# A change to a kernel

A Trainium2 kernel in Tile for eight cores. Each change is traced through the code before it is run; then its result is given, and at the end why.

## The reference

~~~python
import jax, jax.numpy as jnp
from jax import lax
import numpy as np
D_MODEL = 1024
BATCH = 1
SEQ = 512
DEPTH = 1
GRID_W = 64
N_HEADS = 16
HEAD_DIM = D_MODEL // N_HEADS
ATTN_WIDTH = N_HEADS * HEAD_DIM
WIN_ROWS = 8
WIN_COLS = 16
Q_COLS = 16
K_COLS = 32
N_CBLK = GRID_W // Q_COLS
LRU_WIDTH = D_MODEL
LRU_BLOCKS = 16
LRU_BLOCK = LRU_WIDTH // LRU_BLOCKS
LRU_C = 8.0
CONV_W = 4
CONV_LEFT = 2
D_FF = 2816
FFN_RES = 0.5
EPS = 1e-6
IN_WIDTH = 2 * LRU_WIDTH + 3 * ATTN_WIDTH + 2 * D_MODEL
kernel_name = 'hybrid_rglru_natten_macaron_block'
def _rmsnorm(x, g):
    xf = x.astype(jnp.float32)
    y = xf * lax.rsqrt(jnp.mean(xf * xf, axis=-1, keepdims=True) + EPS)
    return (y * g.astype(jnp.float32)).astype(x.dtype)
def _swiglu(h, w_gu, w_down):
    g, u = jnp.split(h @ w_gu, 2, axis=-1)
    return (jax.nn.silu(g) * u) @ w_down
def _centred_dwconv(x, w, b):
    S = x.shape[1]
    xp = jnp.pad(x, ((0, 0), (CONV_LEFT, CONV_W - 1 - CONV_LEFT), (0, 0)))
    y = b
    for k in range(CONV_W):
        y = y + xp[:, k:k + S] * w[k]
    return y
def _lin_combine(left, right):
    a1, b1 = left
    a2, b2 = right
    return a1 * a2, a2 * b1 + b2
def _rglru_scan(xc, w_gates, b_gates, lam):
    B_, S, W = xc.shape
    xb = xc.reshape(B_, S, LRU_BLOCKS, LRU_BLOCK)
    gates = jnp.einsum('bsni,gnio->gbsno', xb, w_gates.astype(jnp.float32)).reshape(2, B_, S, W)
    gates = gates + b_gates.astype(jnp.float32)[:, None, None, :]
    r = jax.nn.sigmoid(gates[0])
    i = jax.nn.sigmoid(gates[1])
    log_a = -LRU_C * r * jax.nn.softplus(-lam.astype(jnp.float32))
    a = jnp.exp(log_a)
    bx = jnp.sqrt(-jnp.expm1(2.0 * log_a)) * (i * xc)
    _, h = lax.associative_scan(_lin_combine, (a, bx), axis=1)
    return h
def _col_tables():
    qc = np.arange(GRID_W).reshape(N_CBLK, Q_COLS)
    kstart = np.clip(np.arange(N_CBLK) * Q_COLS - WIN_COLS // 2, 0, GRID_W - K_COLS)
    kc = kstart[:, None] + np.arange(K_COLS)[None, :]
    cs = np.clip(qc - WIN_COLS // 2, 0, GRID_W - WIN_COLS)
    valid = (kc[:, None, :] >= cs[:, :, None]) & (kc[:, None, :] < cs[:, :, None] + WIN_COLS)
    dc = np.clip(kc[:, None, :] - qc[:, :, None], -(WIN_COLS - 1), WIN_COLS - 1) + WIN_COLS - 1
    return kc, valid, dc
def _neighbourhood_attention(q, k, v, rpb):
    B_, S, H, Dh = q.shape
    rows = S // GRID_W
    kr = min(WIN_ROWS, rows)
    kc, valid, dc = _col_tables()
    kg = k.reshape(B_, rows, GRID_W, H, Dh)[:, :, kc]
    vg = v.reshape(B_, rows, GRID_W, H, Dh)[:, :, kc]
    qg = jnp.moveaxis(q.reshape(B_, rows, N_CBLK, Q_COLS, H, Dh), 1, 0)
    rpb32 = rpb.astype(jnp.float32)
    mask = valid[None, None, :, :, None, :]
    def row_block(args):
        r, q_r = args
        rs = jnp.clip(r - kr // 2, 0, rows - kr)
        k_r = lax.dynamic_slice_in_dim(kg, rs, kr, axis=1)
        v_r = lax.dynamic_slice_in_dim(vg, rs, kr, axis=1)
        s = jnp.einsum('bnqhd,brnkhd->bhnqrk', q_r, k_r, preferred_element_type=jnp.float32)
        dr = rs + jnp.arange(kr) - r + WIN_ROWS - 1
        bias = rpb32[:, dr][:, :, dc]
        s = s + jnp.transpose(bias, (0, 2, 3, 1, 4))[None]
        s = jnp.where(mask, s, -jnp.inf)
        shp = s.shape
        p = jax.nn.softmax(s.reshape(shp[:4] + (kr * K_COLS,)), axis=-1).reshape(shp)
        return jnp.einsum('bhnqrk,brnkhd->bnqhd', p.astype(v.dtype), v_r)
    o = lax.map(row_block, (jnp.arange(rows), qg))
    return jnp.moveaxis(o, 0, 1).reshape(B_, S, H * Dh)
def setup_float32(seed: int = 0) -> dict:
    key = jax.random.key(0)
    ks = jax.random.split(key, 20)
    f32 = jnp.float32
    nrm = lambda k, shape, s: jax.random.normal(k, shape, f32) * s
    u = jax.random.uniform(ks[10], (DEPTH, 2, LRU_WIDTH), f32, minval=0.9, maxval=0.999)
    sg = u ** (1.0 / LRU_C)
    lru_lambda = jnp.log(sg) - jnp.log1p(-sg)
    return {
        'x': jax.random.normal(ks[0], (BATCH, SEQ, D_MODEL), f32),
        'norm_ffn1': 1.0 + nrm(ks[1], (DEPTH, D_MODEL), 0.02),
        'w_ffn1_gu': nrm(ks[2], (DEPTH, D_MODEL, 2 * D_FF), D_MODEL ** -0.5),
        'w_ffn1_down': nrm(ks[3], (DEPTH, D_FF, D_MODEL), D_FF ** -0.5),
        'norm_mix': 1.0 + nrm(ks[4], (DEPTH, D_MODEL), 0.02),
        'w_in': nrm(ks[5], (DEPTH, D_MODEL, IN_WIDTH), D_MODEL ** -0.5),
        'conv_w': nrm(ks[6], (DEPTH, CONV_W, LRU_WIDTH), CONV_W ** -0.5),
        'conv_b': nrm(ks[7], (DEPTH, LRU_WIDTH), 0.01),
        'lru_w_gates': nrm(ks[8], (DEPTH, 2, 2, LRU_BLOCKS, LRU_BLOCK, LRU_BLOCK), LRU_BLOCK ** -0.5),
        'lru_b_gates': nrm(ks[9], (DEPTH, 2, 2, LRU_WIDTH), 0.1),
        'lru_lambda': lru_lambda,
        'q_norm': 1.0 + nrm(ks[11], (DEPTH, HEAD_DIM), 0.02),
        'k_norm': 1.0 + nrm(ks[12], (DEPTH, HEAD_DIM), 0.02),
        'rel_pos_bias': nrm(ks[13], (DEPTH, N_HEADS, 2 * WIN_ROWS - 1, 2 * WIN_COLS - 1), 0.1),
        'w_out': nrm(ks[14], (DEPTH, D_MODEL, D_MODEL), D_MODEL ** -0.5),
        'norm_ffn2': 1.0 + nrm(ks[15], (DEPTH, D_MODEL), 0.02),
        'w_ffn2_gu': nrm(ks[16], (DEPTH, D_MODEL, 2 * D_FF), D_MODEL ** -0.5),
        'w_ffn2_down': nrm(ks[17], (DEPTH, D_FF, D_MODEL), D_FF ** -0.5),
    }
def reference_float32(x, norm_ffn1, w_ffn1_gu, w_ffn1_down, norm_mix, w_in, conv_w, conv_b,
              lru_w_gates, lru_b_gates, lru_lambda, q_norm, k_norm, rel_pos_bias, w_out,
              norm_ffn2, w_ffn2_gu, w_ffn2_down):
    B_, S, _ = x.shape
    splits = list(np.cumsum([LRU_WIDTH, LRU_WIDTH, ATTN_WIDTH, ATTN_WIDTH, ATTN_WIDTH, D_MODEL]))
    for l in range(DEPTH):
        x = x + FFN_RES * _swiglu(_rmsnorm(x, norm_ffn1[l]), w_ffn1_gu[l], w_ffn1_down[l])
        h = _rmsnorm(x, norm_mix[l])
        xr, gr, q, k, v, ga, gb = jnp.split(h @ w_in[l], splits, axis=-1)
        xc = _centred_dwconv(xr, conv_w[l], conv_b[l]).astype(jnp.float32)
        h_fwd = _rglru_scan(xc, lru_w_gates[l, 0], lru_b_gates[l, 0], lru_lambda[l, 0])
        h_bwd = jnp.flip(_rglru_scan(jnp.flip(xc, 1), lru_w_gates[l, 1], lru_b_gates[l, 1],
                                     lru_lambda[l, 1]), 1)
        y_lru = ((h_fwd + h_bwd) * jax.nn.gelu(gr.astype(jnp.float32))).astype(x.dtype)
        q = _rmsnorm(q.reshape(B_, S, N_HEADS, HEAD_DIM), q_norm[l]) * (HEAD_DIM ** -0.5)
        k = _rmsnorm(k.reshape(B_, S, N_HEADS, HEAD_DIM), k_norm[l])
        v = v.reshape(B_, S, N_HEADS, HEAD_DIM)
        y_att = _neighbourhood_attention(q, k, v, rel_pos_bias[l]).astype(x.dtype)
        y = jax.nn.sigmoid(ga) * y_lru + jax.nn.sigmoid(gb) * y_att
        x = x + y @ w_out[l]
        x = x + FFN_RES * _swiglu(_rmsnorm(x, norm_ffn2[l]), w_ffn2_gu[l], w_ffn2_down[l])
    return x
_drawn_inputs = setup_float32
def setup_float32(seed=0):
    import zlib
    import numpy as np
    out = dict(_drawn_inputs(seed))
    spreads = {}
    factors = {'norm_ffn1': 5.866,
     'norm_mix': 6.441,
     'lru_b_gates': 4.611,
     'q_norm': 8.0,
     'k_norm': 8.0,
     'rel_pos_bias': 26.106,
     'norm_ffn2': 24.843,
     'conv_b': 5.657}
    for name, (base, spread) in spreads.items():
        noise = np.random.default_rng([zlib.crc32(name.encode()), seed]).standard_normal(out[name].shape)
        drawn = base * np.exp(spread * noise) if base else spread * noise
        out[name] = __import__('jax').numpy.asarray(drawn.astype(out[name].dtype))
    for name, factor in factors.items():
        out[name] = (out[name] * factor).astype(out[name].dtype)
    return out
def setup_inputs():
    return {k: jnp.asarray(v).astype(jnp.bfloat16) for k, v in setup_float32(0).items()}
def reference(**inputs):
    out = reference_float32(**{k: v.astype(jnp.float32) for k, v in inputs.items()})
    return jax.tree.map(lambda v: v.astype(jnp.bfloat16), out)
~~~

## The kernel

This version passes the check below. Parts that the changes do not touch are left out, as marked.

~~~python
import concourse.bass as bass
import concourse.tile as tile
from concourse import mybir
_AX = ("core_a", "core_b", "hbm")
S = 512
D = 1024
FF = 2816
FFC = FF // 8
NH = 2
W = S // NH
CA = 254
MT = [128, 128, 96]
# ... lines 13 to 16 left out
BF = mybir.dt.bfloat16
# ... lines 18 to 23 left out
SET_RSQ = "abs_reciprocal_sqrt_and_small"
SET_SILU = "silu_and_others"
SET_EXP = "exp_and_others"
SET_LN = "natural_log_exp_and_others"
KS = [0, 8, 24, 32]
KIND = [0, 1, 1, 2]
G_XR, G_GR, G_Q, G_K, G_V, G_GA, G_GB = range(7)
# ... lines 31 to 44 left out
def nat(ap, h):
    return ap.rearrange("p (r h c) -> p h r c", h=NH, c=64 // NH)[:, h]
def rc(ap):
    return ap.rearrange("p (r c) -> p r c", c=64 // NH)
def r64(ap):
    return ap.rearrange("p (r c) -> p r c", c=64)
def kernel(tc: tile.TileContext, ins: dict, outs: list) -> None:
# ... lines 52 to 60 left out
    ):
# ... lines 62 to 66 left out
            return pp.tile([128, 8, 128], BF, name="tp", tag="tp", bufs=2)
# ... lines 68 to 84 left out
        win = [cp.tile([128, 8, 128], BF, name=f"win{g}") for g in range(7)]
# ... lines 86 to 100 left out
        def load_win(g):
            nc.sync.dma_start(out=win[g][:], in_=wiv[:, :, g, bass.ds(pid * 128, 128)])
# ... lines 103 to 105 left out
        idn = ctile([128, 128], BF, "idn")
# ... lines 107 to 111 left out
        tiny = ctile([128, 1], F32, "tiny")
        gmix_b = ctile([128, 1], BF, "gmix_b")
        gff2_b = ctile([128, 1], BF, "gff2_b")
        convb_b = ctile([128, 1], BF, "convb_b")
        convw_b = ctile([128, 4], BF, "convw_b")
        bg_b = ctile([128, 2, 2], BF, "bg_b")
        lam_b = ctile([128, 2], BF, "lam_b")
# ... lines 119 to 124 left out
        convb = ctile([128, 1], F32, "convb")
        convw = ctile([128, 4], F32, "convw")
        qkn = ctile([128, 2], F32, "qkn")
        hbg = ctile([128, 2, 2], F32, "hbg")
        lam = ctile([128, 2], F32, "lam")
        la = ctile([128, 2], F32, "la")
        sp4 = ctile([128, 2], F32, "sp4")
        dg = ctile([128, 4, 128], BF, "dg")
        TB = 265
        tbr = ctile([128, 2, TB], BF, "tbr")
# ... lines 135 to 151 left out
        xTg = ctile([128, S], F32, "xTg")
        act = [[[ctile([MT[t], W], BF, f"act{f}_{h}_{t}") for t in range(3)] for h in range(NH)] for f in range(2)]
        part1 = [ctile([128, 8, W], BF, f"part1_{h}") for h in range(NH)]
        hT = [sp.tile([128, 8, W], BF, name=f"hT{h}") for h in range(NH)]
# ... lines 156 to 159 left out
        rstd1b = sp.tile([128, S], F32, name="rstd1b")
        coll = tc.collective(replica_groups=[list(range(8))], shared_outs=shared, sems=len(shared))
        man = tc.manual_schedule(engines={ET.PE, ET.Activation, ET.SP, ET.Pool, ET.DVE})
        with coll as cc, man:
# ... lines 164 to 171 left out
            def warm(n, cols=128):
                w_ = mm()
                for i in range(n):
                    nc.tensor.matmul(
                        w_[:, 0:cols], lhsT=onesm[:],
                        rhs=onesm[:].unsqueeze(1).broadcast_to([128, cols // 128, 128]), start=True, stop=True,
                    )
            def gu_load(wt, src, k0, k1):
# ... lines 180 to 185 stand in the diff
            load_x(2)
            load_x(3)
# ... lines 188 to 197 stand in the diff
            )
            nc.gpsimd.iota(pi[:], pattern=[[0, 1]], base=0, channel_multiplier=1)
            nc.gpsimd.iota(kki[:], pattern=[[1, 32]], base=0, channel_multiplier=0)
            nc.vector.memset(epsq[:], EPS)
            nc.vector.memset(nln4[:], -LN4)
            nc.vector.memset(tiny[:], 1e-30)
# ... lines 204 to 207 left out
            nc.vector.memset(bd1[:], 0.0)
            nc.vector.memset(bd1[0:64, 0:64], 1.0)
            nc.vector.memset(bd1[64:128, 64:128], 1.0)
            nc.vector.tensor_copy(out=idf[:], in_=idn[:])
# ... lines 212 to 218 stand in the diff
                    compare_op=ALU.is_equal, fill=0.0,
                )
                nc.gpsimd.dma_start(out=convw_b[:], in_=ins["conv_w"][0].rearrange("k p -> p k"))
                nc.gpsimd.dma_start(out=rp_dr[:].rearrange("(h f) -> h f", h=2), in_=rp_sb[:])
                nc.gpsimd.dma_start(out=convb_b[:], in_=pcol(ins["conv_b"][0]))
                nc.gpsimd.dma_start(out=bg_b[:], in_=ins["lru_b_gates"][0].rearrange("d g p -> p d g"))
# ... lines 225 to 233 left out
                nc.gpsimd.dma_start(out=tbr[:], in_=tb_dr[:].rearrange("h p j -> p h j"))
                for j, nm in enumerate(("q_norm", "k_norm")):
                    for n in range(2):
                        nc.sync.dma_start(out=qkn_b[n * 64 : n * 64 + 64, j : j + 1], in_=pcol(ins[nm][0]))
                nc.sync.dma_start(out=gff2_b[:], in_=pcol(ins["norm_ffn2"][0]))
            warm(22)
            gps = mm()
            for k in range(8):
                nc.tensor.matmul(
# ... lines 243 to 248 stand in the diff
                for k in range(8):
                    nc.tensor.transpose(tp[:, k, :], xt[i][:, k * 128 : k * 128 + 128], idn[:])
                sl = slice(j * 128, j * 128 + 128)
                nc.vector.tensor_tensor(
                    out=hT[h][:, 0:split, sl], in0=tp[:, 0:split, :],
                    in1=g1T[:, 0:split].unsqueeze(2).broadcast_to([128, split, 128]), op=ALU.mult,
                )
                for k in range(split, 8):
                    nc.scalar.activation(out=hT[h][:, k, sl], in_=tp[:, k, :], func=AF.Copy, scale=g1T[:, k : k + 1])
            def x_sq(i):
                sqj = sp.tile([128, D], BF, name="sqj", bufs=1)
                nc.scalar.activation(out=sqj[:], in_=xt[i][:], func=AF.Square, accum_out=ms[:, i : i + 1])
            def x_rs(h):
                sl = slice(2 * h, 2 * h + 2)
                nc.scalar.activation(
                    out=rs1[:, sl], in_=ms[:, sl], func=AF.Abs_reciprocal_sqrt, scale=1.0 / D, bias=epsq[:]
                )
            def x_bc(h):
                p_ = mm()
                for j in range(2):
                    i = 2 * h + j
                    nc.tensor.matmul(
                        p_[:, j * 128 : j * 128 + 128], lhsT=rs1[:, i : i + 1].broadcast_to([128, 128]), rhs=idf[:],
                        start=True, stop=True,
                    )
                nc.scalar.copy(out=rstd1b[:, h * W : h * W + W], in_=p_[:, 0:W])
# ... lines 275 to 297 left out
            def mask_consts():
# ... lines 299 to 301 left out
                nc.vector.tensor_scalar(out=lo[:, 0:1], in0=qq[:], scalar1=-8.0, scalar2=0.0, op0=ALU.add, op1=ALU.max)
                nc.vector.tensor_copy(out=lo[:, 1:2], in_=qq[:])
                nc.vector.tensor_scalar(out=lo[:, 2:3], in0=qq[:], scalar1=8.0, scalar2=16.0, op0=ALU.add, op1=ALU.min)
                for j in range(3):
                    nc.vector.tensor_scalar(out=msk[:, j, :], in0=kk[:], scalar1=lo[:, j : j + 1], scalar2=None, op0=ALU.subtract)
                nc.vector.tensor_scalar(out=pen[:], in0=msk[:], scalar1=0.0, scalar2=-1e30, op0=ALU.is_lt, op1=ALU.mult)
                nc.vector.tensor_scalar(out=msk[:], in0=msk[:], scalar1=16.0, scalar2=-1e30, op0=ALU.is_ge, op1=ALU.mult)
                nc.vector.tensor_tensor(out=pen[:], in0=pen[:], in1=msk[:], op=ALU.add)
# ... lines 310 to 322 left out
                    for t in range(3):
                        for u in range(2):
                            gu_mm(P6[t][u], wgu1, hT[0], k, t, u)
            gu0(0, 4)
# ... lines 327 to 337 stand in the diff
                p_ = tpf()
                for j in range(2):
                    i = 2 * h + j
                    nc.tensor.matmul(
                        p_[:, j * 128 : j * 128 + 128], lhsT=rs1[:, i : i + 1].broadcast_to([128, 128]), rhs=idf[:],
                        start=True, stop=True,
                    )
                nc.scalar.copy(out=rstd1b[:, h * W : h * W + W], in_=p_[:, 0:W])
            rb = [rstd1b[:, h * W : h * W + W] for h in range(NH)]
            for t in range(3):
                gu_evac(0, 0, t, *P6[t], rb[0])
            def down1(h, s2s, last):
                for s2 in s2s:
                    p_ = mm()
                    for j in range(2):
                        s = 2 * s2 + j
                        for t in range(3):
                            nc.tensor.matmul(
                                p_[:, j * W : j * W + W], lhsT=wd1[: MT[t], t, s * 128 : s * 128 + 128],
# ... lines 357 to 359 left out
                    if s2 % 2 == 0:
                        nc.scalar.copy(out=dst, in_=p_[:])
                    else:
                        nc.vector.tensor_copy(out=dst, in_=p_[:])
                if last:
                    ag(recv1[h][:], part1[h][:], rearrange="R p S c -> S p R c")
            def sum1(h):
                sl = slice(h * W, h * W + W)
                p_ = mm()
                for r in range(8):
                    nc.tensor.matmul(p_[:, 0:W], lhsT=idn[:], rhs=recv1[h][:, r, :], start=(r == 0), stop=(r == 7))
                nc.vector.scalar_tensor_tensor(
                    out=x1b[h][:], in0=p_[:, 0:W], scalar=gmix[:], in1=xTg[:, sl], op0=ALU.mult, op1=ALU.add
                )
                ag(x1g[h][:], x1b[h][:], repeat="R p c -> S p R c")
                nc.vector.tensor_tensor(out=x1[:, sl], in0=p_[:, 0:W], in1=xT[:, sl], op=ALU.add)
                sq = wp.tile([128, W], BF, name="sq")
                nc.scalar.activation(out=sq[:], in_=x1[:, sl], func=AF.Square)
                return sq
            def ss_col(i, sq):
                pss = tpf()
                for j in range(2):
                    nc.tensor.matmul(
                        pss[:, j : j + 1], lhsT=sq[:, j * 128 : j * 128 + 128], rhs=ones_col[:], start=True, stop=True
                    )
                ss = wp.tile([128, 2], F32, name="ssc_s")
                nc.vector.tensor_copy(out=ss[:], in_=pss[:, 0:2])
                ag(ssc[i][:], ss[:], repeat="R p c -> S p R c")
                return ss
            def rstd_col(i):
                m_ = wp.tile([128, 2], F32, name="msc")
                nc.vector.tensor_reduce(out=m_[:], in_=ssc[i][:].rearrange("p r c -> p c r"), axis=AX.X, op=ALU.add)
                nc.vector.tensor_scalar(out=m_[:], in0=m_[:], scalar1=1.0 / D, scalar2=EPS, op0=ALU.mult, op1=ALU.add)
# ... lines 393 to 399 stand in the diff
                        p_[:, j * 128 : j * 128 + 128], lhsT=q_[:, j : j + 1].broadcast_to([128, 128]), rhs=idf[:],
# ... lines 401 to 407 stand in the diff
                nc.tensor.matmul(pb[:, 0:TB], lhsT=jdn[:], rhs=tbr[:, hh, :], start=True, stop=True)
                if eng is nc.gpsimd:
                    pbs = wp.tile([128, TB], BF, name="pbs", bufs=1)
                    nc.scalar.copy(out=pbs[:], in_=pb[:, 0:TB])
                    pb = pbs
                for j in range(3):
                    o = 16 - 8 * j
                    eng.tensor_tensor(
                        out=biasM[:, j, hh, :].rearrange("p (g r k) -> p r g k", r=8, g=2),
                        in0=bass.AP(tensor=pb[:].tensor, offset=pb[:, o : o + 1].offset, ap=[list(pb[:].ap[0]), [31, 8], [16, 2], [1, 16]]),
# ... lines 418 to 431 stand in the diff
            bias_tab(1, nc.vector)
            tp = tpt()
            for i in range(4):
                nc.tensor.transpose(tp[:, i, :], xt[i][:, bass.ds(pid_pe * 128, 128)], idn[:])
            nc.vector.tensor_copy(out=gmix[:], in_=gmix_b[:])
# ... lines 437 to 458 stand in the diff
            nc.vector.tensor_scalar(
                out=qkn[:, 0:1], in0=qkn_b[:, 0:1], scalar1=0.125, scalar2=None, op0=ALU.mult
            )
# ... lines 462 to 487 stand in the diff
            th = mtile("th", F32, (128, 2, S))
            a_ = mtile("a", F32, (128, 2, S))
            a2 = mtile("a2", F32, (128, 2, S))
# ... lines 491 to 497 stand in the diff
                nc.scalar.activation(out=dst, in_=dst, func=AF.Exp, scale=-0.5)
            def proj(h, g):
                p_ = mm()
                for k in range(8):
                    nc.tensor.matmul(
                        p_[:, 0:W], lhsT=win[g][:, k, :], rhs=x1g[h][:, k, :], start=(k == 0), stop=(k == 7)
                    )
                return p_
            def evac(h, dst, p_, off=0, eng=None):
                (eng or nc.vector).tensor_tensor(
                    out=dst[:, off + h * W : off + h * W + W], in0=p_[:, 0:W], in1=rstd[h][:], op=ALU.mult
                )
            def r64b(ap):
                return ap.rearrange("p (r b c) -> p b r c", b=4, c=16)
            def bb(ap):
                return ap.rearrange("p (b rc) -> p b rc", b=4)
            def blk(t_, h):
                return t_[:].rearrange("p (b rc) -> p b rc", b=4)[:, :, 64 * h : 64 * h + 64]
# ... lines 516 to 520 left out
            def evac_v(h, p_):
                nc.vector.tensor_tensor(
                    out=blk(vE, h).rearrange("p b (r c) -> p b r c", c=16), in0=r64b(p_[:, 0:W]), in1=r64b(rstd[h][:]), op=ALU.mult
                )
                odd(vO, vE, h)
# ... lines 526 to 528 left out
            def qk_sq(h, p_):
                qs = wp.tile([128, W], F32, name="qs", bufs=4)
                nc.vector.tensor_tensor(
                    out=qs[:].rearrange("p (b r c) -> p b r c", b=4, c=16), in0=r64b(p_[:, 0:W]), in1=r64b(rstd[h][:]), op=ALU.mult
                )
                q2 = wp.tile([128, W], BF, name="q2", bufs=4)
                nc.scalar.activation(out=q2[:], in_=qs[:], func=AF.Square)
                return qs, q2
            def qk_bd(pq, which, q2):
                nc.tensor.matmul(pq[:, which * W : which * W + W], lhsT=bd1[:], rhs=q2[:], start=True, stop=True)
            def qk_norm(h, qs, ks, rq):
                for dst, p0, p1 in ((qz[0], 0, 64), (qz[1], 64, 128)):
                    nc.vector.scalar_tensor_tensor(
                        out=blk(dst, h)[p0:p1], in0=bb(qs[p0:p1, :]), scalar=qkn[p0:p1, 0:1],
                        in1=bb(rq[p0:p1, 0:W]), op0=ALU.mult, op1=ALU.mult,
                    )
                nc.vector.scalar_tensor_tensor(
                    out=blk(kE, h), in0=bb(ks[:]), scalar=qkn[:, 1:2], in1=bb(rq[:, W : 2 * W]), op0=ALU.mult, op1=ALU.mult,
                )
                odd(kO, kE, h)
            def qk_rs(pq):
                rq = wp.tile([128, 2 * W], F32, name="rq", bufs=2)
                rsqrt(rq[:], pq[:], 1.0 / 64)
                return rq
            CH = [slice(0, CA), slice(CA, S)]
            def conv(c):
                sl = CH[c]
                n = sl.stop - sl.start
                pc = mm()
                for k in range(4):
                    nc.tensor.matmul(
                        pc[:, 0:n], lhsT=dg[:, k, :], rhs=xr[:, sl.start + k : sl.stop + k], start=(k == 0), stop=(k == 3)
                    )
# ... lines 562 to 568 stand in the diff
                r = []
                for g in range(2):
                    pg = mm()
                    nc.tensor.matmul(pg[:, 0:n], lhsT=wgt[:, d, g, :], rhs=xc[:, sl], start=True, stop=True)
                    r.append(pg)
                return r
            def gates_act(c, d, pgs):
                sl = CH[c]
                n = sl.stop - sl.start
                for g, t_ in ((0, tr), (1, ti)):
                    nc.scalar.activation(
                        out=t_[:, d, sl], in_=pgs[g][:, 0:n], func=AF.Tanh, scale=0.5, bias=hbg[:, d, g : g + 1]
                    )
                nc.vector.tensor_scalar(
                    out=tr[:, d, sl], in0=tr[:, d, sl], scalar1=1.0, scalar2=sp4[:, d : d + 1], op0=ALU.add, op1=ALU.mult
                )
            def lru_a(c):
                sl = CH[c]
                nc.scalar.activation(out=a_[:, :, sl], in_=tr[:, :, sl], func=AF.Exp, scale=-1.0)
                nc.gpsimd.tensor_tensor(out=a2[:, :, sl], in0=a_[:, :, sl], in1=a_[:, :, sl], op=ALU.mult)
                nc.scalar.activation(out=th[:, :, sl], in_=tr[:, :, sl], func=AF.Tanh)
            def lru_c(c):
                sl = CH[c]
# ... lines 592 to 598 stand in the diff
                nc.vector.scalar_tensor_tensor(
                    out=a2[:, :, sl], in0=a2[:, :, sl], scalar=1.0, in1=th[:, :, sl], op0=ALU.add, op1=ALU.mult
                )
            def lru_s1(c):
                nc.scalar.activation(out=a2[:, :, CH[c]], in_=a2[:, :, CH[c]], func=AF.Ln, bias=tiny[:])
            def lru_s2(c):
                nc.scalar.activation(out=a2[:, :, CH[c]], in_=a2[:, :, CH[c]], func=AF.Exp, scale=0.5, bias=nln4[:])
            def lru_b(c, eng):
                sl = CH[c]
                eng.tensor_tensor(out=ti[:, :, sl], in0=a2[:, :, sl], in1=ti[:, :, sl], op=ALU.mult)
            def scan(d, c=None):
                kw = dict(op0=ALU.mult, op1=ALU.add)
                if d == 0:
                    sl = CH[c]
                    nc.vector.tensor_tensor_scan(
                        out=hd[0][:, sl], data0=a_[:, 0, sl], data1=ti[:, 0, sl],
                        initial=0.0 if c == 0 else hd[0][:, CA - 1 : CA], **kw
                    )
                else:
                    nc.vector.tensor_tensor_scan(
                        out=hd[1][:, ::-1], data0=a_[:, 1][:, ::-1], data1=ti[:, 1][:, ::-1], initial=0.0, **kw
                    )
# ... lines 621 to 634 left out
            def gg(h):
                sl = hs(h)
                nc.vector.scalar_tensor_tensor(
                    out=gl[:, sl], in0=tga[:, sl], scalar=1.0, in1=gl[:, sl], op0=ALU.add, op1=ALU.mult
                )
            def gtanh(t_, h):
                sl = hs(h)
                nc.scalar.activation(out=t_[:, sl], in_=t_[:, sl], func=AF.Tanh, scale=0.5)
            yb = [cp.tile([128, W], BF, name=f"yb{h}") for h in range(NH)]
            i2 = idn[:].unsqueeze(1).broadcast_to([128, 2, 128])
            def att_s(b):
                kd, j0 = KIND[b], KS[b] // 8
                kt = kO if j0 % 2 else kE
                ps = mm()
                nc.tensor.matmul(ps[:], lhsT=idn[:], rhs=biasM[:, kd].rearrange("p a b -> p (a b)"), start=True, stop=False)
                for hh in range(2):
                    nc.tensor.matmul(
                        ps[:, hh * 256 : hh * 256 + 256],
                        lhsT=qz[hh][:, b * 128 : b * 128 + 128], rhs=kt[:, (j0 // 2) * 128 : (j0 // 2) * 128 + 256],
                        start=False, stop=(hh == 1),
                    )
                return ps
            def att_m(ps):
                nm = wp.tile([128, 2], BF, name="nm", bufs=4)
                nc.vector.tensor_reduce(
                    out=nm[:], in_=ps[:].rearrange("p (a k) -> p a k", a=2), axis=AX.X, op=ALU.max, negate=True
                )
                return nm
            def att_p(b, nm):
# ... lines 664 to 668 left out
                for hh in range(2):
                    for g in range(2):
                        o = (hh * 2 + g) * 128
                        nc.tensor.matmul(
                            pT_[:, o : o + 128], lhsT=grp(kE, kO, j0 + 2 * g),
                            rhs=qz[hh][:, b * 128 : b * 128 + 128], start=False, stop=False,
                        )
                for hh in range(2):
                    nc.tensor.matmul(
                        pT_[:, hh * 256 : hh * 256 + 256].rearrange("p (g q) -> p g q", g=2),
                        lhsT=nm[:, hh : hh + 1].broadcast_to([128, 128]), rhs=i2, start=False, stop=(hh == 1),
                    )
                pe = wp.tile([128, 4, 128], BF, name="pe", bufs=4)
                nc.scalar.activation(out=pe[:].rearrange("p a b -> p (a b)"), in_=pT_[:], func=AF.Exp)
                return pe
            def att_o(b, pe):
                k0 = KS[b]
                po = mm()
                for hh in range(2):
                    for g in range(2):
                        nc.tensor.matmul(
                            po[:, hh * 65 : hh * 65 + 65], lhsT=pe[:, hh * 2 + g, :], rhs=vP[:, k0 // 8 + 2 * g, hh, :],
                            start=(g == 0), stop=(g == 1),
                        )
                return po
            def att_n(po):
# ... lines 695 to 841 stand in the diff
            sqs = []
            for h in range(NH):
                sl = hs(h)
# ... lines 845 to 847 left out
                nc.vector.scalar_tensor_tensor(
                    out=rc(x2b[h][:]), in0=rc(p2[:, 0:W]), scalar=hgff2[:], in1=nat(x1s[:], h), op0=ALU.mult, op1=ALU.add
                )
                ag(x2g[h][:], x2b[h][:], repeat="R p c -> S p R c")
                nc.vector.scalar_tensor_tensor(
                    out=rc(x2[:, sl]), in0=rc(p2[:, 0:W]), scalar=0.5, in1=nat(x1[:], h), op0=ALU.mult, op1=ALU.add
                )
                sq = wp.tile([128, W], BF, name="sq")
                nc.scalar.activation(out=sq[:], in_=x2[:, sl], func=AF.Square)
                sqs.append(sq)
            for h in range(NH):
                ss_col(2 + h, sqs[h])
            x2r = cp.tile([128, S], BF, name="x2r")
            nc.gpsimd.tensor_copy(out=x2r[:], in_=x2[:])
            def gu2_mm(h, t):
                pg, pu = mm(), mm()
                for u, p_ in ((0, pg), (1, pu)):
                    for k in range(8):
                        gu_mm(p_, wgu2, x2g[h], k, t, u)
                return pg, pu
            def down2(h, j):
                q = 2 * h + j
                part2 = cp.tile([128, 8, 128], BF, name=f"part2_{q}")
                for fh in range(2):
                    p_ = mm()
# ... lines 873 to 884 left out
            def sum2(q):
                h, j = q // 2, q % 2
                po = mm()
                c0 = h * W + j * 128
# ... lines 889 to 925 left out
~~~

## The check

Each version is built for the chip and then run in the instruction-level simulator with its race detector on. The run must end, and the outputs must be finite and agree with the reference within bounds. A version can fail by a data race, a semaphore race, a deadlock, NaN or inf, wrong values, a read of memory that it has not written, or a refusal by the build. The simulator fills memory that was never written with NaN and refuses most reads of bytes that still belong to an earlier tile. Tile gives a tile its slot at its first write; tiles of one tag take their slots in the order in which the code first writes them, while other ready work may be reordered; a deadlock over slots is found when the kernel is built. The race detector takes semaphore waits and drains, with what follows from them, as order. Queue order serves between TensorE's matmuls and transposes, except in the row-tile case below; on another engine it does not order a compute instruction's write after an earlier compute instruction's read, whatever the distance. It also counts as data races, when nothing orders them, two engines on one PSUM bank and 32-partition quadrant, reads included; two matmuls from different row tiles of one tiling mode into one bank and quadrant; and two Pool instructions in which different Q7 cores both read or both write the same 16 partitions, the cores being counted from each operand's start partition. A wait on an engine's compute instruction covers its earlier compute instructions. Most reads of SBUF or PSUM bytes last written under another tensor's name are refused, padding included.

## Change 1, to the kernel above

~~~diff
--- before.py
+++ after.py
@@ -180,6 +180,8 @@
                 load_gu(wt, src, k0, k1)
             load_x(0)
             nc.scalar.dma_start(out=g1r[:], in_=ins["norm_ffn1"][0:1, :])
+            with nc.allow_non_contiguous_dma(reason="tiny"):
+                nc.scalar.dma_start(out=lam_b[:], in_=ins["lru_lambda"][0].rearrange("d p -> p d"))
             load_x(1)
             load_gu(wgu1, ins["w_ffn1_gu"], 0, 2)
             load_gu(wgu1, ins["w_ffn1_gu"], 2, 4)
@@ -188,10 +190,10 @@
             load_gu(wgu1, ins["w_ffn1_gu"], 4, 6)
             load_gu(wgu1, ins["w_ffn1_gu"], 6, 8)
             load_wd(wd1, ins["w_ffn1_down"])
-            for g in (G_XR, G_Q, G_K, G_GR, G_GA, G_GB):
+            for g in (G_XR, G_Q, G_K, G_GR):
                 load_win(g)
             nc.vector.memset(onesm[:], 1.0)
-            nc.scalar.preload_act_table_set(SET_RSQ)
+            nc.scalar.preload_act_table_set(SET_LN)
             nc.gpsimd.affine_select(
                 out=idn[:], in_=onesm[:], pattern=[[1, 128]], base=0, channel_multiplier=-1,
                 compare_op=ALU.is_equal, fill=0.0,
@@ -212,7 +214,6 @@
             wgv = ins["lru_w_gates"][0].rearrange("d g n i o -> n i d g o")
             with nc.allow_non_contiguous_dma(reason="tiny"):
                 nc.gpsimd.dma_start(out=rp_sb[:, 16 : 16 + 465], in_=ins["rel_pos_bias"][0].rearrange("h a b -> h (a b)"))
-                nc.gpsimd.dma_start(out=lam_b[:], in_=ins["lru_lambda"][0].rearrange("d p -> p d"))
                 nc.gpsimd.dma_start(out=gmix_b[:], in_=pcol(ins["norm_mix"][0]))
                 nc.gpsimd.affine_select(
                     out=jdn[:], in_=onesm[:], pattern=[[1, 128]], base=-127, channel_multiplier=1,
@@ -243,6 +244,11 @@
                     gps[:, k : k + 1], lhsT=g1r[0:1, k * 128 : k * 128 + 128], rhs=onesm[0:1, 0:1], start=True, stop=True
                 )
             nc.vector.tensor_copy(out=g1T[:], in_=gps[:, 0:8])
+            nc.vector.tensor_scalar(out=lam[:], in0=lam_b[:], scalar1=-1.0, scalar2=None, op0=ALU.mult)
+            nc.vector.tensor_tensor(out=la[:], in0=lam[:], in1=lam_b[:], op=ALU.min)
+            nc.scalar.activation(out=la[:], in_=la[:], func=AF.Exp)
+            nc.scalar.activation(out=la[:], in_=la[:], func=AF.Ln, bias=1.0)
+            nc.scalar.preload_act_table_set(SET_RSQ)
             def x_t(i, split):
                 h, j = i // 2, i % 2
                 tp = tpt()
@@ -327,11 +333,6 @@
             x_t(2, 8)
             gu0(4, 6)
             x_t(3, 8)
-            nc.vector.tensor_scalar(out=lam[:], in0=lam_b[:], scalar1=-1.0, scalar2=None, op0=ALU.mult)
-            nc.vector.tensor_tensor(out=la[:], in0=lam[:], in1=lam_b[:], op=ALU.min)
-            nc.scalar.preload_act_table_set(SET_LN)
-            nc.scalar.activation(out=la[:], in_=la[:], func=AF.Exp)
-            nc.scalar.activation(out=la[:], in_=la[:], func=AF.Ln, bias=1.0)
             gu0(6, 8)
             nc.scalar.preload_act_table_set(SET_SILU)
             for h in range(2):
@@ -393,7 +394,7 @@
                 q_ = wp.tile([128, 2], F32, name="rsc")
                 nc.gpsimd.tensor_tensor(out=q_[:], in0=m_[:], in1=mhalf[:], op=ALU.pow)
                 return q_
-            def rstd_bc(q_):
+            def rstd_bc(q_, act_=False):
                 p_ = tpf()
                 for j in range(2):
                     nc.tensor.matmul(
@@ -401,7 +402,10 @@
                         start=True, stop=True,
                     )
                 r = wp.tile([128, W], F32, name="rstd", bufs=3)
-                nc.vector.tensor_copy(out=r[:], in_=p_[:, 0:W])
+                if act_:
+                    nc.scalar.copy(out=r[:], in_=p_[:, 0:W])
+                else:
+                    nc.vector.tensor_copy(out=r[:], in_=p_[:, 0:W])
                 return r
             def bias_tab(hh, eng):
                 pb = mm()
@@ -418,14 +422,19 @@
                         in1=pen[:, j, :].rearrange("p (g k) -> p g k", g=2).unsqueeze(1).broadcast_to([128, 8, 2, 16]),
                         op=ALU.add,
                     )
-            def bias_t(j):
+            def bias_mm(j):
                 tp = tpt()
                 for hh in range(2):
                     for g in range(2):
                         nc.tensor.transpose(tp[:, 2 * hh + g, :], biasM[:, j, hh, g * 128 : g * 128 + 128], idn[:])
+                return tp
+            def bias_cp(j, tp):
                 nc.scalar.copy(out=biasT[:, j].rearrange("p a b c -> p (a b) c"), in_=tp[:, 0:4, :])
             gu(0, 1, 0, wgu1, hT[1], rb[1])
             gu(0, 1, 1, wgu1, hT[1], rb[1])
+            for g in (G_GA, G_GB):
+                nc.gpsimd.tensor_copy(out=win[g][0:1, 0, 0:1], in_=tbr[0:1, 0, 0:1])
+                load_win(g)
             down1(0, range(2), False)
             bias_tab(0, nc.gpsimd)
             down1(0, range(2, 4), True)
@@ -437,22 +446,6 @@
             nc.vector.tensor_copy(out=xT[:], in_=tp[:, 0:4, :].rearrange("p a b -> p (a b)"))
             nc.vector.tensor_scalar(out=xTg[:], in0=xT[:], scalar1=gmix[:], scalar2=None, op0=ALU.mult)
             gu(0, 1, 2, wgu1, hT[1], rb[1])
-            nc.vector.tensor_copy(out=convb[:], in_=convb_b[:])
-            nc.vector.tensor_copy(out=convw[:], in_=convw_b[:])
-            nc.vector.tensor_scalar(out=hbg[:], in0=bg_b[:], scalar1=0.5, scalar2=None, op0=ALU.mult)
-            for k in range(4):
-                nc.vector.tensor_scalar(
-                    out=dg[:, k, :], in0=idn[:], scalar1=convw[:, k : k + 1], scalar2=None, op0=ALU.mult
-                )
-            nc.scalar.preload_act_table_set(SET_EXP)
-            bias_t(0)
-            sq_0 = sum1(0)
-            bias_t(1)
-            down1(1, range(2), False)
-            s0 = ss_col(0, sq_0)
-            nc.vector.tensor_copy(out=win[G_V][0:1, 0, 0:1], in_=s0[0:1, 0:1])
-            load_win(G_V)
-            down1(1, range(2, 4), True)
             nc.vector.tensor_scalar(out=lam[:], in0=lam[:], scalar1=0.0, scalar2=None, op0=ALU.max)
             nc.vector.tensor_tensor(out=sp4[:], in0=lam[:], in1=la[:], op=ALU.add)
             nc.vector.tensor_scalar(out=sp4[:], in0=sp4[:], scalar1=4.0, scalar2=None, op0=ALU.mult)
@@ -462,26 +455,37 @@
             nc.vector.tensor_copy(out=qkn[:, 1:2], in_=qkn_b[:, 1:2])
             nc.vector.tensor_copy(out=gff2[:], in_=gff2_b[:])
             nc.vector.tensor_scalar(out=hgff2[:], in0=gff2[:], scalar1=0.5, scalar2=None, op0=ALU.mult)
+            nc.vector.tensor_copy(out=convb[:], in_=convb_b[:])
+            nc.vector.tensor_copy(out=convw[:], in_=convw_b[:])
+            nc.vector.tensor_scalar(out=hbg[:], in0=bg_b[:], scalar1=0.5, scalar2=None, op0=ALU.mult)
+            for k in range(4):
+                nc.vector.tensor_scalar(
+                    out=dg[:, k, :], in0=idn[:], scalar1=convw[:, k : k + 1], scalar2=None, op0=ALU.mult
+                )
+            nc.scalar.preload_act_table_set(SET_EXP)
+            bt0 = bias_mm(0)
+            sq_0 = sum1(0)
+            down1(1, range(1), False)
+            s0 = ss_col(0, sq_0)
+            nc.vector.tensor_copy(out=win[G_V][0:1, 0, 0:1], in_=s0[0:1, 0:1])
+            load_win(G_V)
+            down1(1, range(1, 4), True)
+            bias_cp(0, bt0)
             spool.__exit__(None, None, None)
             mpool = tc.sbuf_pool(name="mix", bufs=1, reuse_waits="tile")
             mp = mpool.__enter__()
             def mtile(name, dt=F32, shape=(128, S)):
                 return mp.tile(list(shape), dt, name=name)
             xr = mtile("xr", BF, (128, S + 4))
-            nc.gpsimd.memset(xr[:, 0:2], 0.0)
-            nc.gpsimd.memset(xr[:, S + 2 : S + 4], 0.0)
             gl = mtile("gl")
             gin = mtile("gin")
             tga = mtile("tga")
             tgb = mtile("tgb")
             qz = [mtile(f"qz{hh}", BF) for hh in range(2)]
-            nc.gpsimd.memset(qz[0][64:128, :], 0.0)
-            nc.gpsimd.memset(qz[1][0:64, :], 0.0)
             kE = mtile("kE", BF)
             kO = mtile("kO", BF, (128, 384))
             vE = mtile("vE", BF)
             vO = mtile("vO", BF, (128, 384))
-            xcf = mtile("xcf")
             xc = mtile("xc", BF)
             tr = mtile("tr", F32, (128, 2, S))
             ti = mtile("ti", F32, (128, 2, S))
@@ -491,7 +495,6 @@
             hd = [mtile(f"hd{d}") for d in range(2)]
             yl = hd[0]
             vP = mtile("vP", BF, (128, 7, 2, 65))
-            nc.gpsimd.memset(vP[:, :, :, 64:65], 1.0)
             rstd = [None, None]
             def rsqrt(dst, src, scale):
                 nc.scalar.activation(out=dst, in_=src, func=AF.Ln, scale=scale, bias=epsq[:])
@@ -562,7 +565,6 @@
                 nc.vector.tensor_scalar(
                     out=xc[:, sl], in0=pc[:, 0:n], scalar1=convb[:], scalar2=None, op0=ALU.add
                 )
-                nc.scalar.activation(out=xcf[:, sl], in_=pc[:, 0:n], func=AF.Identity, bias=convb[:])
             def gates_mm(c, d):
                 sl = CH[c]
                 n = sl.stop - sl.start
@@ -592,7 +594,7 @@
                 n = sl.stop - sl.start
                 nc.vector.scalar_tensor_tensor(
                     out=ti[:, :, sl], in0=ti[:, :, sl], scalar=1.0,
-                    in1=xcf[:, sl].unsqueeze(1).broadcast_to([128, 2, n]), op0=ALU.add, op1=ALU.mult,
+                    in1=xc[:, sl].unsqueeze(1).broadcast_to([128, 2, n]), op0=ALU.add, op1=ALU.mult,
                 )
             def lru_w(c):
                 sl = CH[c]
@@ -695,147 +697,157 @@
                 rsm = wp.tile([128, 2], F32, name="rsm")
                 pov = po[:, 0:130].rearrange("p (a d) -> p a d", a=2)
                 nc.vector.reciprocal(out=rsm[:].unsqueeze(2), in_=pov[:, :, 64:65])
-                on = wp.tile([128, 2, 64], BF, name="on")
+                on = wp.tile([128, 2, 64], BF, name="on", bufs=4)
                 for hh in range(2):
                     nc.scalar.activation(out=on[:, hh], in_=pov[:, hh, 0:64], func=AF.Copy, scale=rsm[:, hh : hh + 1])
                 tp = tpt()
                 nc.tensor.transpose(tp[:, 0, :], on[:].rearrange("p a d -> p (a d)"), idn[:])
                 return tp
+            ya = [mtile(f"ya{h}", F32, (128, W)) for h in range(NH)]
             def att_y(b, tp):
-                ya = wp.tile([128, 128], F32, name="ya")
                 c0 = 16 * b
                 r16 = lambda ap: ap.rearrange("p (r c) -> p r c", c=16)
                 nc.vector.scalar_tensor_tensor(
-                    out=r16(ya[:]), in0=r64(tgb[:])[:, :, c0 : c0 + 16], scalar=1.0, in1=r16(tp[:, 0, :]), op0=ALU.add, op1=ALU.mult
-                )
-                h = b // 2
-                ybv = rc(yb[h][:])[:, :, 16 * (b % 2) : 16 * (b % 2) + 16]
-                nc.vector.tensor_tensor(out=ybv, in0=r16(ya[:]), in1=r64(yl[:])[:, :, c0 : c0 + 16], op=ALU.add)
+                    out=rc(ya[b // 2][:])[:, :, 16 * (b % 2) : 16 * (b % 2) + 16],
+                    in0=r64(tgb[:])[:, :, c0 : c0 + 16], scalar=1.0, in1=r16(tp[:, 0, :]), op0=ALU.add, op1=ALU.mult
+                )
+            def att_f(h):
+                nc.vector.tensor_tensor(out=rc(yb[h][:]), in0=rc(ya[h][:]), in1=nat(yl[:], h), op=ALU.add)
             def yl_of(h, eng):
                 v = lambda t_: nat(t_[:], h)
                 eng.tensor_tensor(out=v(hd[0]), in0=v(hd[0]), in1=v(hd[1]), op=ALU.add)
                 eng.tensor_tensor(out=v(yl), in0=v(hd[0]), in1=v(gl), op=ALU.mult)
             rc0 = rstd_col(0)
+            nc.gpsimd.memset(xr[:, 0:2], 0.0)
+            nc.gpsimd.memset(xr[:, S + 2 : S + 4], 0.0)
+            nc.gpsimd.memset(qz[0][64:128, :], 0.0)
+            nc.gpsimd.memset(qz[1][0:64, :], 0.0)
+            nc.gpsimd.memset(vP[:, :, :, 64:65], 1.0)
             p_xr0 = proj(0, G_XR)
+            rstd[0] = rstd_bc(rc0, True)
+            evac(0, xr, p_xr0, 2)
             p_q0 = proj(0, G_Q)
-            rstd[0] = rstd_bc(rc0)
-            evac(0, xr, p_xr0, 2)
             qs0, q20 = qk_sq(0, p_q0)
+            bt1 = bias_mm(1)
+            conv(0)
+            sq_1 = sum1(1)
+            bias_cp(1, bt1)
+            g00 = gates_mm(0, 0)
+            g01 = gates_mm(0, 1)
             p_k0 = proj(0, G_K)
+            gates_act(0, 0, g00)
             ks0, k20 = qk_sq(0, p_k0)
-            sq_1 = sum1(1)
-            conv(0)
-            p_gr0 = proj(0, G_GR)
             s1 = ss_col(1, sq_1)
+            gates_act(0, 1, g01)
             nc.vector.tensor_copy(out=wo[0:1, 0, 0:1], in_=s1[0:1, 0:1])
             nc.sync.dma_start(out=wo[:], in_=ins["w_out"][0].rearrange("(k p) c -> p k c", p=128))
             load_gu(wgu2, ins["w_ffn2_gu"], 0, 4)
             load_gu(wgu2, ins["w_ffn2_gu"], 4, 8)
             load_wd(wd2, ins["w_ffn2_down"])
-            g00 = gates_mm(0, 0)
-            g01 = gates_mm(0, 1)
+            p_gr0 = proj(0, G_GR)
+            rc1 = rstd_col(1)
             evac(0, gl, p_gr0)
-            gates_act(0, 0, g00)
-            gates_act(0, 1, g01)
+            lru_a(0)
             gelu_a(0)
+            lru_c(0)
             p_ga0 = proj(0, G_GA)
-            rc1 = rstd_col(1)
-            lru_a(0)
-            lru_c(0)
             evac(0, tga, p_ga0)
             gelu_b(0)
             gtanh(tga, 0)
-            nc.scalar.preload_act_table_set(SET_LN)
-            p_xr1 = proj(1, G_XR)
-            p_q1 = proj(1, G_Q)
-            rstd[1] = rstd_bc(rc1)
-            lru_w(0)
-            evac(1, xr, p_xr1, 2)
-            qs1, q21 = qk_sq(1, p_q1)
-            p_k1 = proj(1, G_K)
+            p_gb0 = proj(0, G_GB)
+            evac(0, tgb, p_gb0)
+            gtanh(tgb, 0)
             pq0 = tpf()
             qk_bd(pq0, 0, q20)
             qk_bd(pq0, 1, k20)
+            rstd[1] = rstd_bc(rc1, True)
+            nc.scalar.preload_act_table_set(SET_LN)
+            lru_w(0)
+            p_xr1 = proj(1, G_XR)
+            p_q1 = proj(1, G_Q)
+            evac(1, xr, p_xr1, 2)
             rq0 = qk_rs(pq0)
+            lru_s1(0)
+            qs1, q21 = qk_sq(1, p_q1)
+            lru_s2(0)
+            p_k1 = proj(1, G_K)
             ks1, k21 = qk_sq(1, p_k1)
-            lru_s1(0)
-            p_gb0 = proj(0, G_GB)
+            qk_norm(0, qs0, ks0, rq0)
+            lru_b(0, nc.gpsimd)
             conv(1)
-            evac(0, tgb, p_gb0)
             pq1 = tpf()
             qk_bd(pq1, 0, q21)
             qk_bd(pq1, 1, k21)
-            lru_s2(0)
             rq1 = qk_rs(pq1)
             nc.scalar.preload_act_table_set(SET_EXP)
-            qk_norm(0, qs0, ks0, rq0)
-            p_gr1 = proj(1, G_GR)
             p_v0 = proj(0, G_V)
             evac_v(0, p_v0)
-            qk_norm(1, qs1, ks1, rq1)
+            p_gr1 = proj(1, G_GR)
             g10 = gates_mm(1, 0)
             g11 = gates_mm(1, 1)
+            qk_norm(1, qs1, ks1, rq1)
             evac(1, gl, p_gr1)
             gates_act(1, 0, g10)
             gates_act(1, 1, g11)
+            p_v1 = proj(1, G_V)
             lru_a(1)
             lru_c(1)
+            evac_v(1, p_v1)
             gelu_a(1)
-            p_v1 = proj(1, G_V)
-            evac_v(1, p_v1)
             p_ga1 = proj(1, G_GA)
-            evac(1, tga, p_ga1)
             ps0 = att_s(0)
             p_gb1 = proj(1, G_GB)
-            evac(1, tgb, p_gb1)
             nm0 = att_m(ps0)
+            evac(1, tga, p_ga1)
             gelu_b(1)
             gtanh(tga, 1)
+            evac(1, tgb, p_gb1)
+            gtanh(tgb, 1)
             ps1 = att_s(1)
+            nm1 = att_m(ps1)
+            lru_w(1)
+            pe0 = att_p(0, nm0)
             tpv = tpt()
             for j in range(7):
                 nc.tensor.transpose(tpv[:, j, :], grp(vE, vO, j), idn[:])
-            nc.scalar.copy(
+            nc.scalar.preload_act_table_set(SET_LN)
+            pe1 = att_p(1, nm1)
+            ps2 = att_s(2)
+            ps3 = att_s(3)
+            lru_s1(1)
+            lru_s2(1)
+            scan(0, 0)
+            nc.vector.tensor_copy(
                 out=vP[:, :, :, 0:64], in_=tpv[:, 0:7, :].rearrange("p j (a d) -> p j a d", a=2)
             )
-            gtanh(tgb, 0)
-            gtanh(tgb, 1)
-            nc.scalar.preload_act_table_set(SET_LN)
-            lru_w(1)
-            pe0 = att_p(0, nm0)
-            nm1 = att_m(ps1)
-            lru_s1(1)
-            lru_s2(1)
-            pe1 = att_p(1, nm1)
-            bias_t(2)
-            ps2 = att_s(2)
+            nm2 = att_m(ps2)
             gg(0)
             gg(1)
-            lru_b(0, nc.gpsimd)
+            po0 = att_o(0, pe0)
+            bt2 = bias_mm(2)
             lru_b(1, nc.vector)
             scan(1)
-            scan(0, 0)
             scan(0, 1)
-            nm2 = att_m(ps2)
-            po0 = att_o(0, pe0)
             tp0 = att_n(po0)
             po1 = att_o(1, pe1)
+            bias_cp(2, bt2)
+            pe2 = att_p(2, nm2)
             yl_of(0, nc.vector)
-            yl_of(1, nc.gpsimd)
             tp1 = att_n(po1)
-            pe2 = att_p(2, nm2)
-            ps3 = att_s(3)
             att_y(0, tp0)
+            nm3 = att_m(ps3)
             att_y(1, tp1)
+            att_f(0)
             ag(yg[0][:], yb[0][:], repeat="R p c -> S p R c")
-            nm3 = att_m(ps3)
+            pe3 = att_p(3, nm3)
             po2 = att_o(2, pe2)
-            pe3 = att_p(3, nm3)
+            yl_of(1, nc.vector)
             tp2 = att_n(po2)
             po3 = att_o(3, pe3)
             att_y(2, tp2)
             tp3 = att_n(po3)
             att_y(3, tp3)
+            att_f(1)
             ag(yg[1][:], yb[1][:], repeat="R p c -> S p R c")
             nc.scalar.preload_act_table_set(SET_SILU)
             nc.vector.tensor_scalar(out=x1s[:], in0=x1[:], scalar1=gff2[:], scalar2=None, op0=ALU.mult)
~~~

### Trace

1. Hunks in order.
- lam_b load moves from the Pool queue to the Activation queue.
- win[G_GA] and win[G_GB] leave the first load loop. The first table set becomes SET_LN, with SET_RSQ after la.
- The lam/la work moves up before x_t.
- rstd_bc gains `act_`, which evacuates on ScalarE.
- bias_t splits into bias_mm (PE into a tp tile) and bias_cp (ScalarE into biasT).
- A Pool write to one win[g] element, then load_win, for G_GA and G_GB.
- The convb/convw/dg group moves; down1(1) splits into range(1) and range(1,4).
- Memsets of xr, qz and vP move after rc0.
- xcf is removed and lru_c reads xc.
- `on` gets bufs=4; ya becomes two mix tiles; att_f is new.
- The whole mix order is rewritten, over tags mm and tp.

2. lam and la. `lam` = -lam_b, then `la` = min(lam, lam_b), Exp, Ln with bias 1.0. Does every reader come after the DMA, and are the tables right? lam_b is written by the Activation DMA under its own name, before the DVE read. SET_LN is `natural_log_exp_and_others`, which the Trainium skill's ScalarE page says holds exp and ln together. SET_RSQ is loaded before any printed call of x_rs, and `lam` is changed by max only later, before sp4. The value of sp4 is unchanged. Closed.

3. win[G_GA] and win[G_GB]. `nc.gpsimd.tensor_copy(out=win[g][0:1, 0, 0:1], in_=tbr[0:1, 0, 0:1])` reads a bf16 SBUF element of tbr, which the Pool-queue DMA `out=tbr[:]` fills earlier. Both operands are SBUF, so Pool is legal. The element is then overwritten by load_win on SP, a write after write on one tile, which the framework's tracking orders with a semaphore. The first reader is proj(0, G_GA), much later. SP stalls until tbr has landed, but tbr's DMA comes earlier in the program, so there is no cycle. Closed.

4. Capacity of the tags. P6 holds six tiles while tpf() serves the `rstd1b` broadcast, and tp has bufs=2 of one bank each. With eight banks, the consistent reading is mm = 6 slots and tp = 2, with tpf sharing tp. The definitions of mm and tpf are left out; the stricter reading (tpf shares tp) is traced.

5. tp slots, A and B, in write order.
- xT transposes: A, read by gmix-era DVE copy.
- bt0: B, held.
- ss_col(0): A, after the xT copy; freed by its DVE copy.
- rstd_bc(rc0): A, after the ss copy; the Activation copy frees it.
- bt1: B, freed by bias_cp(1) after sum1(1).
- ss_col(1): A.
- pq0: B, after bias_cp(1).
- rstd_bc(rc1): A, after the ss copy.
- pq1: A, after the rstd[1] copy.
- tpv: B, after qk_rs(pq0).
- bt2: A, after the rq1 Ln.
- tp0: B, after the vP copy, which is printed before it.
- tp1: A, after bias_cp(2), also printed before it.
- tp2: B, after att_y(0).
- tp3: A, after att_y(1).

Each releasing read stands earlier in the code than the write that needs it. No slot cycle in tp.

6. Could pT_ in att_p also be a tp tile? Its allocation is left out. In the passing order tp0 and tp1 were both alive when att_p(2) ran, with att_y(0) later, so in a two-slot tag pT_ would have had to wait for att_y(0). It is likely elsewhere; mm is taken.

7. mm slots. p_xr0, p_q0, conv(0) and sum1(1) are each read before the next is written. Then g00 (2) + g01 (2) + p_k0 make five live; gates_act(0,0), qk_sq and gates_act(0,1) drain them before p_gr0. Middle: p_xr1 + p_q1 make two. Later p_gr1 + g10 + g11 make five, drained before p_v1. Then p_ga1, ps0, p_gb1 make three, all read before ps1. End: ps3 is written, then po0, po1 and pT of block 2, and att_m(ps3) follows. ps3 therefore survives three newer tiles of six. Then pT of block 3, po2, po3. The peak is five. Closed, for round-robin slots too.

8. wp tags. qs and q2 have four slots each for at most four live tiles; rq two for rq0 and rq1; rstd three. sq_0 is consumed by ss_col(0) before sum1(1) writes sq_1; rc0 is consumed by rstd_bc before rc1. nm and pe have four. `on` with four only loosens.

9. Engine-order cycle around rc0? DVE evac(0, xr) waits for ScalarE's copy of rstd, which waits for PE's broadcast, which waits for Pool's pow, which waits for the DVE reduce. All are earlier in the code. Pool's memsets follow pow and wait for older users of the freed staging memory. No cycle. The collective sequence stays recv1[0], x1g[0], ssc[0], recv1[1], x1g[1], ssc[1], the same on all cores.

10. Padding and first writes. conv(0) reads xr columns 0..256; the memset fills 0..1 and evac(0) fills 2..257. conv(1) reads 254..515; evac(1) fills 258..513 and the second memset 514..515. qz's zero halves are set on Pool before qk_norm, and qz is first read in att_s. vP column 64 is memset before att_o(0); columns 0..63 come from `nc.vector.tensor_copy` of tpv, before att_o(0) in the code. All written under their own names.

11. biasT. KIND = [0,1,1,2]. att_p(0) needs kind 0, from bias_cp(0); att_p(1) and att_p(2) kind 1, from bias_cp(1); att_p(3) kind 2, from bias_cp(2), printed before it. biasM is complete since both bias_tab calls precede bias_mm(0). Closed.

12. LRU chain. lru_a(0) follows both gates_act(0, ·), lru_c(0) follows, then lru_w(0), lru_s1(0), lru_s2(0), lru_b(0). scan(0,0) comes after lru_b(0) on Pool and touches only columns 0..253. scan(1) and scan(0,1) come after lru_b(1). scan(0,1) takes hd[0] column 253 from scan(0,0), two scans back. The DVE is in order but reads after writes still need a wait; the framework emits it for tracked tiles. Values are as before.

13. xc for xcf. lru_c now has in0 fp32 and in1 bf16 broadcast, both SBUF from partition 0. The Vector page says operands are computed in FP32. Rounding adds at most about 0.4% relative to bx, the rounding the gates already see; no amplification beyond the scan's weighted sum. Outputs are bf16, so a wrong-value failure is unlikely, though the bounds are not printed.

14. att_y and att_f. For b = 0, 1 it writes rc(ya[0]) columns 0..15 and 16..31; for b = 2, 3 ya[1]. nat(yl, h) gives [128, 8, 32], matching rc(ya[h]) and rc(yb[h]). att_f(0) stands after att_y(0), att_y(1) and yl_of(0); att_f(1) after att_y(2), att_y(3) and yl_of(1). tgb is fully tanh'ed before. The sum equals the old per-block one.

15. Tables. gtanh and gelu_a run under SET_EXP (exp and tanh); pe0 also. Then SET_LN serves pe1's Exp, lru_s1, lru_s2 and the later Exp. The two gtanh(tgb) calls are now before that load. gelu_b(0) sits beside gtanh(tga, 0), as before. Closed.

16. Space. Mix loses xcf (2 KiB) and gains two ya of 1 KiB; wp loses 512-byte ya slots and gains 256-byte `on` slots. No meaningful growth.

17. PSUM banks. The conv no longer has ScalarE and DVE reading one bank; att_n's reciprocal precedes the ScalarE reads through rsm. New ScalarE and DVE readers each own their tile. No new collision.

18. Weighing. No step ends in a fault. The riskiest change is holding bt0 and bt2 in the two-slot tp tag across other tp users; it closes on `bias_cp(2, bt2)` standing before `tp1 = att_n(po1)`, and likewise for bt0. What remains is the rounding of xc and the left-out definitions. The forecast is that the version passes.

Verdict before the run: it passes the check (chance of passing: 85 in 100).

### Result

The version passed the check.

## Why change 1 passed

A near version gave wrong values:

~~~text
AssertionError: relative error 3.922092e-01 > 2e-2
assert 0.3922091613698954 < 0.02
~~~

From that version to this one:

~~~diff
--- before.py
+++ after.py
@@ -823,4 +823,5 @@
             nm2 = att_m(ps2)
             gg(0)
+            gg(1)
             po0 = att_o(0, pe0)
             bt2 = bias_mm(2)
@@ -841,5 +842,4 @@
             pe3 = att_p(3, nm3)
             po2 = att_o(2, pe2)
-            gg(1)
             yl_of(1, nc.vector)
             tp2 = att_n(po2)
~~~

One place where this order can break is the gate on `gl`. `gg(h)` works on `gl[:, sl]` with `sl = hs(h)`. The body of `hs` is left out, but `x2[:, sl]` with the same `sl` is squared into the `W`-wide `sq`, so a plain slice of that width is the token half at `h * W`, as in `evac`. The near run bears it out: a `gg(1)` that touched only the columns of `yl_of(1)` would have left the values unchanged. `yl_of(h, eng)` cuts differently: `nat` takes 32 of every 64 columns in all eight rows. So `yl_of(0, nc.vector)` multiplies by `gl` at tokens from both halves, and both gates must come first in the code. The passing version has `gg(0)`, then `gg(1)`, ahead of `yl_of(0, nc.vector)`.

The near version put `gg(1)` just before `yl_of(1, nc.vector)`. There `yl_of(0, nc.vector)` read the second token half of `gl` without the factor `tga + 1`, and `att_f(0)` passed that on to `yb[0]`. `yl_of(1, nc.vector)` still saw both gates. The run gave finite wrong values, relative error 0.392 against 2e-2. The framework tracks accesses in the order of the code: a tracked read takes the last write before it in the code, so a gate placed later produces an ordered, race-free, wrong product.

On a chip. No chip run of this version is shown, and a pass in the simulator leaves that open.

The trace in hindsight. The forecast was right. No single step decided it. The deciding order, `gg(1)` before `yl_of(0, nc.vector)`, was never tested: step 12 stops at the scans and step 14 takes `yl_of(0)` as given. Step 10 is false where it says "conv(1) reads 254..515": the slice ends at 512 + 3 exclusive, so the last column read is 514, still covered by the memset of 514..515. Steps 4 to 7 rest on a guessed slot count and on the unprinted allocation of `pT_`; step 11 rests on left-out lines of `att_p`. The pass settles that the slots build without deadlock and that reading `xc` in place of `xcf` stays within the bounds.

To carry over. When a reordering moves in-place updates split one way (token halves) around a consumer split another way (column halves), check that every part of the update the consumer's slice touches comes before it in the code.
